# A change to a kernel

A Trainium2 kernel in raw Bass. Each change is traced through the code before it is run; then its result is given, and at the end why.

## The inputs

From the reference program:

~~~python
D_MODEL = 1024
BATCH = 1
SEQ = 1024
DEPTH = 1
D_MIX = 2 * D_MODEL
D_CONV = D_MIX // 2
D_LRU = D_MIX - D_CONV
CONV_GROUPS = 8
LRU_HEADS = 8
LRU_HEAD_DIM = D_LRU // LRU_HEADS
CONV_KERNEL = 31
SHORT_CONV = 4
LRU_C = 8.0
D_IN = 3 * D_CONV + 2 * D_LRU
EPS = 1e-6
GRID_W = 64
CTX_LEN = 256
N_MIXERS = 2
M_HEADS = 4
M_DV = D_MODEL // M_HEADS
M_DK = M_DV // 2
M_CHUNK = 128
M_PROJ = 2 * M_HEADS * M_DK + 2 * M_HEADS * M_DV + 4 * M_HEADS
F_GROUPS = 8
F_GROUP_DIM = D_MODEL // F_GROUPS
FFN_DIM = 2816
CONV_W = 3
_drawn_inputs = setup_inputs
def setup_inputs(seed=0):
    out = dict(first_inputs(seed))
    for name, value in second_inputs(seed + 1).items():
        if name != "x":
            out[name + "_2"] = value
    return out
def setup_inputs(seed=0):
    import zlib
    import numpy as np
    out = dict(_drawn_inputs(seed))
    spreads = {}
    factors = {'dw_b': 3.961,
     'cln_b': 6.651,
     'pw2_b': 3.675,
     'br': 8.0,
     'bi': 5.924,
     'ffn_conv_b_2': 7.823}
    for name, (base, spread) in spreads.items():
        noise = np.random.default_rng([zlib.crc32(name.encode()), seed]).standard_normal(out[name].shape)
        drawn = base * np.exp(spread * noise) if base else spread * noise
        out[name] = __import__('jax').numpy.asarray(drawn.astype(out[name].dtype))
    for name, factor in factors.items():
        out[name] = (out[name] * factor).astype(out[name].dtype)
    return out
~~~

## The kernel

This version passes the check below. Parts that the changes do not touch are left out, as marked.

~~~python
from contextlib import ExitStack
import concourse.bass as bass
from concourse import mybir
F32 = mybir.dt.float32
F32R = mybir.dt.float32r
ALU = mybir.AluOpType
ACT = mybir.ActivationFunctionType
ds = bass.ds
P = 128
EPS = 1e-6
BIG = 1e30
GRID = 64
def block_pair_kernel(nc, A, out):
    x, ctx = A["x"][0], A["ctx_2"][0]
    SEQ, D = x.shape
    CTX = ctx.shape[0]
    KD = D // P
    NT = SEQ // P
    NC = CTX // P
# ... lines 20 to 23 left out
    HEADS, DK, DV = 4, P, D // 4
    ALL = CTX + SEQ
    NCH = ALL // P
    HQ = HEADS * DK
# ... lines 28 to 32 left out
    VW = DV + 1
    O_PAIRS = (HQ // P + KD) // 2
    mod_w, w_in, pw2_w, w_out = A["mod_w"][0], A["w_in"][0], A["pw2_w"][0], A["w_out"][0]
    ada_w, m_in_w, m_out_w = A["ada_w_2"][0], A["m_in_w_2"][0], A["m_out_w_2"][0]
# ... lines 37 to 39 left out
    xT_d = dram("xT_d", [D, SEQ])
    ctxT_d = dram("ctxT_d", [D, CTX])
    cs_d = dram("cs_d", [D, SEQ])
    x2_d = dram("x2_d", [D, SEQ])
# ... lines 44 to 47 left out
    um_d = dram("um_d", [2, NCH, 2 * HEADS, P])
    v_d = dram("v_d", [NCH, P, D])
    act_d = dram("act_d", [FFN, SEQ])
    x3_d = dram("x3_d", [D, SEQ])
# ... lines 52 to 77 left out
    with ExitStack() as ctxs:
# ... lines 79 to 84 left out
        def share(total, *events):
            at_count = 0
            for name, n in events:
                shared[name] = (total, at_count)
                at_count += n
        share("x_high", ("xh_L1", KD), ("xh_G1", KD), ("xh_G2", KD), ("xh_G3", KD), ("xh_c", KD), ("xh_Gx", KD), ("xh_r", NT), ("xh_G6", 2 * KD), ("xh_G7", KF))
        share("x_low", ("xl_L1", KD), ("xl_G1", KD), ("xl_G2", KD), ("xl_G3", KD), ("xl_c", KD), ("xl_Gx", KD), ("xl_r", NT), ("xl_G6", 2 * KD), ("xl_G7", KF))
        share("dve_stage", *((n, 1) for n in ("stage_zero", "pv", "diag", "mod_ok", "pj", "sc_ok", "ln_diag", "n1_ms", "n1_diag", "n1_diag1", "n1_copy", "lf_sb", "rows_sb", "rec_zero", "h_rec0", "h_rec1", "n2_diag0", "n3_diag0", "n2_diag1", "n3_diag1", "n4_diag0", "n4_diag1")))
        share("pe_stage", *((n, 1) for n in ("c_ps", "stage_ps", "r_ps", "ctxT_ps", "mean_ps", "var_ps", "ln_r", "stat1_ps", "n1_r2", "n1_r1", *(f"{n}{h}" for h in range(2) for n in ("n2_ps", "n3_ps")), "n4_ps0", "n4_ps1")))
        share("act_stage", *((n, 1) for n in ("rms", "lam_e", "ctxn", "ln_sd", "n1_sd1", "n1_sd2", "f_e", "n2_sd0", "n3_sd0", "n2_sd1", "n3_sd1", "n4_sd0", "n4_sd1")))
        for a, b, n in (("xsh", "w_ok", KD), ("xsl", "va_ok", KD), ("i_ok", "kw_ok", KD), ("r_ok", "t_ps", KD), ("th_ok", "e_ok", KD),
                        ("m2", "q2_ok", KD), ("mult_ok", "d_ok", KD), ("lx_sb", "s_ps", KD), ("ls_sb", "den_ps", KD), ("a_ok", "num_ps", KD),
                        ("xT_sb", "hs_ok", NT)):
            share(f"{a}_then_{b}", (a, n), (b, 0))
        share("act_rows", ("side_tmp", (SIDE - 1) * (KD - 1)), ("ln_sq", KD), ("sq_ok", KD), ("ysq_ok", 2 * KD), ("zsq_ok", 3 * KD))
        share("dve_rows", ("side_read", KD - 1), ("ln_sub", KD), ("ln_sum", KD - 1), ("ln_t", KD), ("yconv_ok", KD), ("x1_ok", KD),
              ("x2n", KD), ("x2_sb", KD), *((f"{n}{h}", KD) for h in range(2) for n in ("x3_sb", "h2_t")))
        for n in range(4):
            share(f"tile_in{n}", (f"mod_in{n}", 32), (f"ada_in{n}", 16 * KD if n < 3 else 0), (f"late_in{n}", 16 * len(range(n, 4 * KD, 3)) if n < 3 else 0), (f"act_in{n}", 0))
        for s in range(2):
            share(f"cs_tile_in{s}", (f"mod_in{4 + s}", 32), (f"cs_in{s}", 0))
            share(f"res_tile_in{s}", (f"mod_in{6 + s}", 32), (f"res_in{s}", 0))
        for n, name in enumerate(("g_in", "g_high", "g_low")):
            share(f"x_in{n}_then_v_out{n}", (f"x_in{n}", 16), (name, KD * (32 if n == 0 else 1)), (f"v_out{n}", 0))
        share("x_in3_then_v_bias_in", ("x_in3", 16), ("g_used", KD), ("v_bias_in", 0))
        for a, b, n in (("xT_ps", "v_ps", NT), ("h_t", "v_sb", KD)):
            share(f"{a}_then_{b}", (a, n), (b, 0))
        share("c_in_then_lf_out", ("c_in", 16), ("lf_out", 0))
        share("pool_stage", ("msum_zero", 1), ("pads_zero", 1))
        for v in range(2):
            share(f"pair_in{v}", (f"oq_in{v}", 16 * O_PAIRS), (f"q_in{v}", 0))
        for name, n in (("hi", 7), ("lo", 7), ("used", 7)):
            share(f"pair_{name}", (f"oq_{name}", n * O_PAIRS), (f"q_{name}", 0))
        share("pair_weight_sums", ("os_ok", 4 * O_PAIRS), ("s_ok", 0))
        share("pair_bank_sums", ("osum_ok", 7 * O_PAIRS), ("sum_ok", 0))
        share("pair_first_copy", ("opair_copy", O_PAIRS), ("pair_copy", 0))
        share("pair_token_high", ("tk_hi", 3 * KD // 2), ("t3_hi", KD // 2), ("xt_hi", 0))
        share("pair_token_low", ("tk_lo", 3 * KD // 2), ("xt_lo", 0))
        share("pair_token_sums", ("tk_sum", 3 * KD // 2), ("t3_sum", KD // 2), ("t3_lo", KD // 2), ("t23_add", 0))
        def ev(name):
            name = shared.get(name, (name, 0))[0]
            if name not in sems:
                sems[name] = sem(name)
            return sems[name]
# ... lines 129 to 132 left out
        def at(name, n):
            return ev(name), n + (1 if name in BEGIN_AT_ONE else shared.get(name, (name, 0))[1])
        with nc.sbuf_tensor("mod_tiles", [P, 2 * KD, SEQ], F32) as mod_t:
# ... lines 136 to 138 left out
        with nc.sbuf_tensor("ctx_memory", [P, 4 * SEQ], F32) as ctx_mem:
# ... lines 140 to 146 left out
        with nc.sbuf_tensor("combined_tokens", [P, 4, KD // 2, SEQ // 2], F32R) as CT:
# ... lines 148 to 178 left out
        T = [SCR[:, 0:SEQ], SCR[:, VP:VP + SEQ]] + [SCR[:, VP + LP + SEQ * n:VP + LP + SEQ * (n + 1)] for n in range(5)]
# ... lines 180 to 182 left out
        ls_t, sg_t, vc_t, th_t, cs_t = (b2[:, n * D:(n + 1) * D] for n in range(3, 8))
        ada_t = [b2[:, n * D:(n + 1) * D] for n in (3, 6, 7)]
        EARLY, LATE = 2, 4
        ada_acc = [(T[0], T[3]), (T[1], T[6])]
        side_t = [b2[:, n * D:(n + 1) * D] for n in range(3)] + [T[5]] + [b2[:, n * D:(n + 1) * D] for n in range(3)]
        gate_acc = ctx_mem[:, SEQ:2 * SEQ]
        def early_sums(n):
            return n if n <= KD else 2 * n - KD
        side_tmp = (T[4], T[2])
        late_acc = ctx_mem[:, 0:LATE * D]
        late_t = (T[2], T[3], T[5])
        LATE_AFTER = (5, 5, 6, 6, 5, 5)
        lru_out = [b2[:, n * D:(n + 1) * D] for n in (4, 5, 0, 1, 2)] + [T[0], T[1], T[3]]
        sq_t = (T[2], T[3], T[4])
        xsH = XCH[:].rearrange("p k t -> p (k t)")[:, 0:SEQ]
        xsL = XCL[:].rearrange("p k t -> p (k t)")[:, 0:SEQ]
# ... lines 199 to 205 left out
        LATE_PS = PS[2][:, SEQ // 2:SEQ // 2 + LATE * KD]
        cn = B1[:, 4:6, :].rearrange("p a (b t) -> p (a b) t", t=CTX)
        xs_t, r_t, i_t, a_t, msum_t = T[2:7]
        kctx = b1[:, 2 * ALL:2 * ALL + HQ // P * CTX].rearrange("p (h t) -> p h t", t=CTX)
        ctx_t = SCR[:, VP + LP + 3 * SEQ:].rearrange("p (c d) -> p c d", c=NC)
        HALF = SEQ // 2
# ... lines 212 to 218 left out
        H = [strips(mod_t[:, 0:KD, :], n) for n in range(4)] + [halves(ctx_mem[:, SEQ * n:SEQ * (n + 1)]) for n in range(4)]
# ... lines 220 to 273 left out
        def o_column(s):
            return HQ + 2 * P * s if s < K_PAIRS else 2 * HQ + D + 2 * P * (s - K_PAIRS)
# ... lines 276 to 288 left out
        M = []
        for d, flat in enumerate((b1, b2)):
# ... lines 291 to 296 left out
            loaded = [("q", HQ, HEADS), ("k", HQ, HEADS), ("U", HQ, HEADS), ("M", HQ, HEADS), ("va", HEADS * VW, HEADS)]
            n_loaded = sum(n for _, n, _ in loaded)
            m["slots"] = []
            second_slot = (2 * ALL, HQ)[d]
            for slot, (buf, off) in enumerate(((SCR, d * n_loaded), (flat, second_slot))):
                take(buf, off, *loaded)
                m["slots"].append({name: m[name] for name, _, _ in loaded} | {
# ... lines 304 to 316 left out
        def chunk_of(n, d):
            if isinstance(n, int):
                return n if d == 0 else (NC - 1 - n if n < NC else NC + NCH - 1 - n)
            return n if d == 0 else n * -1 + (NC + NCH - 1)
# ... lines 321 to 350 left out
        CX = Product(HQ // P, tiles=HQ // P + 1)
        Q_TILES, QK_TILES = HQ // P, 2 * HQ // P
# ... lines 353 to 360 left out
        K_PAIRS = (QK_TILES - Q_TILES) // 2
        DIRECT = [len(range(n, Q_TILES + 1, 2)) for n in range(2)]
        PAIR = GxG.T % 2
        STORES = [n + O_PAIRS for n in DIRECT]
        v_bias = T[6]
        v_stage = [b1[:, 2 * ALL + LATE * D + HALF * n:2 * ALL + LATE * D + HALF * (n + 1)] for n in range(3)]
# ... lines 367 to 375 left out
        KT_BANK = G5.T % 2
        assert KT_BANK == H_PS[0]
        KT, QK = PS[KT_BANK][:, 0:HQ], PS[1 - KT_BANK][:, 0:HQ]
        DC = [PS[b][:, HALF:HALF + VW] for b in (KT_BANK, 1 - KT_BANK)]
# ... lines 380 to 412 left out
        def bc(a, n):
            return a.rearrange("p (h o) -> p h o", o=1).to_broadcast([a.shape[0], a.shape[1], n])
        def recurrence(eng, prepare, heads, readout=None):
# ... lines 416 to 420 left out
            assert NC == 2 and NT % 2 == 0
# ... lines 422 to 428 left out
        def is_final(x):
# ... lines 430 to 435 stand in the diff
        block = ctxs.enter_context(nc.Block())
        @block.sync
        def _(sp):
# ... lines 439 to 447 left out
            def l1_load(U):
                if U < 2 * KD:
                    unit(U, U % 2, cols_of(w_in, 0, KD, (1 - U % 2) * D + P * (U // 2)))
# ... lines 451 to 453 left out
                unit(U, U % 2, cols_of(w_in, 0, KD, part * D + P * i))
# ... lines 455 to 459 left out
            def ada_load(n):
# ... lines 461 to 463 left out
                w, c = (mod_w, 2 * D) if h == 0 else (ada_w, D * (h - 1))
                sp.dma_start(ada_t[n % 3], w[P * k:P * (k + 1), c:c + D]).then_inc(ev(f"ada_in{n % 3}"), 16)
            for t in range(2 * KD):
                k, c = t % KD, (D, 0)[t // KD]
                sp.dma_start(mod_t[:, t, :], mod_w[P * k:P * (k + 1), c:c + D]).then_inc(ev(f"mod_in{t // 2}"), 16)
            l1_load(0)
            l1_load(1)
            for q in range(KD):
                sp.wait_ge(*at(f"mod_in{q}", 32))
# ... lines 473 to 483 left out
            for U in range(4, 2 * KD):
                l1_load(U)
                for n in range(3 + 4 * (U - 4), min(3 + 4 * (U - 3), (1 + EARLY) * KD)):
# ... lines 487 to 504 left out
            def cs_load(t, s, i):
                sp.wait_ge(*at(f"cs_free{s}", i))
                sp.dma_start(T[s], cs_d[ds(P * t, P), :]).then_inc(ev(f"cs_in{s}"), 16)
            sp.wait_ge(*at("cs_out", 16 * KD))
            sp.wait_ge(*at("xl_G1", KD))
            sp.wait_ge(*at("conv_ok", KD))
            def late_load(n):
                if n == 0:
                    sp.wait_ge(*at("xl_G2", KD))
                elif n >= 3:
                    sp.wait_ge(*at("late_summed", n - 2))
                h, k = divmod(n, KD)
                sp.dma_start(late_t[n % 3], ada_w[P * k:P * (k + 1), D * (EARLY + h):D * (EARLY + h + 1)]).then_inc(ev(f"late_in{n % 3}"), 16)
            n_late = 0
            for t in range(KD):
                unit(G2.U + t, t % 2, cols_of(pw2_w, 0, KD, P * t))
                cs_load(t, t % 2, t // 2)
                for n in range(n_late, n_late + (LATE_AFTER[t - 2] if t >= 2 else 0)):
                    late_load(n)
                    n_late += 1
            for s in range(2):
                unit(G3.U + s, s, cols_of(w_out, 0, KD, s * P))
            sp.wait_ge(*at("ctxT_out", 16))
            sp.wait_ge(*at("xl_G3", KD))
            sp.dma_start(cn, ctxT_d.rearrange("(k p) t -> p k t", p=P)).then_inc(ev("ctx_in"), 16)
# ... lines 530 to 538 left out
            def proj_unit(t):
                slot = (GxG.U + t) % 2
                if t >= V_FIRST:
                    (_, half), u = V_PASSES[(t - V_FIRST) // 4], (t - V_FIRST) % 4
                    rows, c = V_STEP * P * u, 2 * HQ + HALF * half
# ... lines 544 to 547 left out
            def proj_store(e):
                s = e % 2
                sp.wait_ge(*at("proj_sb", e + 1))
                dst, src = (gates_d, stage[s][P - 4 * HEADS:P, :]) if e == 0 else \
                    (qkvo_d[NC:NCH, :, e - 1, :].rearrange("c p t -> p c t"), stage[s][:, CTX:ALL].rearrange("p (c t) -> p c t", t=P))
                sp.dma_start(dst, src).then_inc(ev(f"proj_out{s}"), 16)
# ... lines 554 to 559 left out
            for t in range(CX.n):
                unit(CX.U + t, (CX.U + t) % 2, cols_of(m_in_w, 0, KD, HQ + P * t))
# ... lines 562 to 564 left out
            for c in range(NC):
# ... lines 566 to 580 left out
            sp.wait_ge(*at("kctx_out", 16 * NC))
            sp.dma_start(RI[0:HEADS, :], gates_d[0:HEADS, :]).then_inc(ev("rows_in"), 16)
            sp.dma_start(UN[0][32:32 + HEADS, :], gates_d[2 * HEADS:3 * HEADS, :]).then_inc(ev("rows_in"), 16)
            sp.dma_start(v_bias, A["m_in_b_2"][0][2 * HQ:2 * HQ + D].rearrange("(o n) -> o n", o=1).to_broadcast([P, D])).then_inc(ev("v_bias_in"), 16)
# ... lines 585 to 596 left out
            def rows_store():
                sp.wait_ge(*at("rows_sb", 1))
                for q, (f, b) in enumerate(zip(RQ, UN)):
                    for d, r in enumerate((f[0:HEADS, :], b[32:32 + HEADS, :])):
                        row = (2 * q + d) * HEADS
                        dst, src = (rows_d[row:row + HEADS, :], r) if q < 3 else \
                            (um_d[d][:, (q - 3) * HEADS:(q - 2) * HEADS, :].rearrange("c h t -> h c t"), r.rearrange("h (c t) -> h c t", t=P))
# ... lines 604 to 610 stand in the diff
                sp.dma_start(m["va"][:, :, 0:DV], v_d[c].rearrange("p (h e) -> p h e", h=HEADS)).then_inc(ev(f"chunk_in{d}{slot}"), 16)
                n_rows = 2 * HEADS if outputs else HEADS
                sp.dma_start(m["UM" if outputs else "U"], um_d[d, c, 0:n_rows].rearrange("(o h) t -> o h t", o=1).to_broadcast([P, n_rows, P])).then_inc(ev(f"chunk_in{d}{slot}"), 16)
# ... lines 614 to 633 left out
            def gate_load(n):
                sp.dma_start(by_block(H_GATE[n]), qkvo_d[NC + ORDER[n], :, GATE_ROW // P - KD:GATE_ROW // P, :].rearrange("p (a b) t -> p a b t", a=2)).then_inc(ev(f"o_in{n % 4}"), 16)
            pair_load(0)
            v_store(3)
            for s in range(O_PAIRS):
# ... lines 639 to 641 left out
                        sp.wait_ge(*at(f"v_out{n}", 16 * len(range(n, NCH * 2, 3))))
                    sp.dma_start(ROWS, rows_d[0:NCOL, :]).then_inc(ev("gate_rows_in"), 16)
# ... lines 644 to 662 stand in the diff
                half_unit(t)
            sp.wait_ge(*at("hs_ok", NT))
# ... lines 665 to 700 left out
            def act_load(n):
                if n >= KD + 4:
                    sp.wait_ge(*at("xl_G7", n - 3))
                sp.dma_start(act_in_t[n % 4], act_d[n * P:(n + 1) * P, :]).then_inc(ev(f"act_in{n % 4}"), 16)
# ... lines 705 to 736 left out
        def _(pool):
# ... lines 738 to 744 left out
            nc.gpsimd.memset(avg[:], 1.0 / D).then_inc(step.sem, 1)
# ... lines 746 to 783 left out
            for j in range(KD):
# ... lines 785 to 794 left out
                if j == KD - 3:
                    pool.wait_ge(*at("ada_used", EARLY))
# ... lines 797 to 828 left out
            for u in range(2, KD + 1):
                low(G1.U + u, (G1.U + u) % 2)
                if u == 2:
                    conv_sum(KD - 1)
            low_tiles(G2)
            pool.wait_ge(*at("xl_G2", KD))
            nc.gpsimd.memset(T[4], 0.0).then_inc(ev("ssq_ok"), 1)
            nc.gpsimd.memset(T[6], 0.0).then_inc(ev("ssq_ok"), 1)
            low_tiles(G3)
            low_tiles(CX)
            low_tiles(GxG)
# ... lines 840 to 854 left out
            for q in range(7 * O_PAIRS):
# ... lines 856 to 859 left out
                elif i in (5, 6) and 0 < s < O_PAIRS - 1:
                    for n in range(2 * i - 10, 2 * i - 8):
# ... lines 862 to 874 stand in the diff
                t, q = H[n].rearrange("p a (b e) -> p a b e", b=2), slice(HEADS * n, HEADS * (n + 1))
                tt(t, t, small[:, 5, q].rearrange("p (a b e) -> p a b e", a=2, e=1).to_broadcast([P, 2, 2, DV]), ALU.mult).then_inc(ev("hn_ok"), 1)
# ... lines 877 to 935 left out
            for q in range(LAST_Q):
# ... lines 937 to 940 left out
                elif 6 <= q <= 9:
                    weight_sum(1, q - 6)
                elif i in (5, 6) and 0 < s < PAIRS - 1:
# ... lines 944 to 965 left out
        def _(act):
# ... lines 967 to 1006 left out
            f(small[:, 1, 0:NT + NC], small[:, 0, 0:NT + NC], ACT.Sqrt, scale=1.0 / D, bias=eps[:]).then_inc(ev("rms"), 1)
# ... lines 1008 to 1057 left out
            def side_init(j):
# ... lines 1059 to 1062 left out
                f(side_t[j][:, 0:d], bias.to_broadcast([P, d]), ACT.Copy).then_inc(ev("side_init"), 1)
# ... lines 1064 to 1151 left out
            act.wait_ge(*at("ada_summed", early_sums((1 + EARLY) * KD)))
# ... lines 1153 to 1177 left out
            for k in range(KD):
# ... lines 1179 to 1181 left out
                if k >= 2:
                    act.wait_ge(*at("xl_G2", k - 1))
# ... lines 1184 to 1226 left out
            def proj(e, bias, ctx=False):
# ... lines 1228 to 1230 left out
                act.wait_ge(*at(f"proj_out{s}", 8 * e - 8 * s))
                if ctx:
                    step.sig(f(stage[s][:, 0:CTX], PS[2 + s][:, 0:CTX], ACT.Identity, bias=bias))
                step.sig(f(stage[s][:, CTX:ALL], PS[b][:], ACT.Identity, bias=bias))
                step.wait()
# ... lines 1236 to 1243 stand in the diff
            for t in range(1, Q_TILES + 1):
                if t >= 2:
# ... lines 1246 to 1278 left out
            def o_finish(s, v):
                act.wait_ge(*at("osum_ok", SUMS * s + (4, 7)[v]))
                row = stage[v][:, CTX:ALL]
                if s < K_PAIRS:
                    c = Q_TILES + 2 * s + v
                    step.link(f(row, row, ACT.Identity, bias=pcol("m_in_b", c)))
                else:
                    t = 2 * (s - K_PAIRS) + v
# ... lines 1287 to 1289 left out
                act.dma_start(qkvo_d[NC:NCH, :, c, :].rearrange("c p t -> p c t"), row.rearrange("p (c t) -> p c t", t=P)).then_inc(ev(f"proj_out{v}"), 16)
# ... lines 1291 to 1313 left out
            act.wait_ge(*at("oq_used", 7 * O_PAIRS))
            high_at(G5.U, 0)
# ... lines 1316 to 1324 stand in the diff
                    ins = f(m["M"][:, h, :], m["M"][:, h, :], ACT.Exp, scale=-1.0, bias=gate_col(COLS, 0, n, d)[:, h:h + 1])
                ins.then_inc(ev("e_ok"), 1)
# ... lines 1327 to 1488 left out
            def down_high(g, first, end):
                for k in range(first, end):
# ... lines 1491 to 1493 left out
                    else:
                        act.wait_ge(*at(f"act_in{n % 4}", 16 * (n // 4 - KD // 4 + 1)))
# ... lines 1496 to 1588 left out
        def _(pe):
            mm = nc.tensor.matmul
            def product(ps, w, kc, X, n, ready=None, before=0, release=None, narrow=None):
                XHt, XLt = X
                step_n = min(n, 512)
# ... lines 1594 to 1684 left out
            def scale_tile(k):
                pe.wait_ge(*at(f"mod_in{k // 2}", 32))
# ... lines 1687 to 1697 left out
            for c in range(NC):
# ... lines 1699 to 1709 left out
            def gate_column(step_n):
                if step_n % 2 == 0 and step_n // 2 < KD:
                    c = step_n // 2
                    mm(PS[2][:, 2 * EARLY * KD + c:2 * EARLY * KD + c + 1], gate_acc[:, c * P:(c + 1) * P], ones[:], start=True, stop=True)
            def ada_column(h, step_n):
                if step_n < 2 * KD:
                    n, acc = 2 * KD * h + step_n, ada_acc[h][step_n % 2]
                    c = step_n // 2
                    ins = mm(PS[2][:, n:n + 1], acc[:, c * P:(c + 1) * P], ones[:], start=True, stop=True)
                    if step_n == 2 * KD - 1:
# ... lines 1720 to 1737 left out
            for U in range(2, 2 * KD):
                if U == 9:
                    pe.wait_ge(*at("ada_summed", early_sums((1 + EARLY) * KD)))
# ... lines 1741 to 1767 left out
            for t in range(2, KD):
# ... lines 1769 to 1772 left out
                elif t == KD - 2:
                    pe.wait_ge(*at("ln_sum", KD - 1))
                    token_sums(PS[3], T[5], event="var_ps")
                elif t == KD - 1:
                    pe.wait_ge(*at("ln_diag", 1))
                    stat(PS[3], T[6], event="ln_r")
                b = (G1.T + t) % 2
                tile(G1.U + t, (G1.U + t) % 2, PS[b], taken[b], (G1.T + t) // 2, release="x_used_G1" if t == KD - 1 else None)
            opening(G2, "xl_G2", 3)
            def late_columns(step_n):
                if step_n == 0:
                    pe.wait_ge(*at("late_summed", LATE * KD))
                for c in range(2 * step_n, min(2 * step_n + 2, LATE * KD)):
                    ins = mm(LATE_PS[:, c:c + 1], late_acc[:, c * P:(c + 1) * P], ones[:], start=True, stop=True)
                    if c == LATE * KD - 1:
                        ins.then_inc(ev("late_ps"), 1)
            group(G2, release="x_used_G2", opened=True, narrow=late_columns)
            group(G3, "xl_G3")
# ... lines 1791 to 1818 left out
            def v_block(n, c, U, u):
                if u == 0:
                    if n >= 8:
                        pe.wait_ge(*at("v_sb", n - 7))
                    elif n >= 4:
# ... lines 1824 to 1826 left out
            def v_pass(p, blocks):
                for u in range(4):
# ... lines 1829 to 1831 left out
                    for kk in range(V_STEP):
                        k = V_STEP * u + kk
                        for i, c in enumerate(blocks):
                            if k == 0:
                                v_block(V_BLOCKS * p + i, c, U, u)
                            X_H, X_L, t0 = (XCH, XCL, P * c) if c < NC else (XH, XL, P * (c - NC))
# ... lines 1838 to 1844 left out
            def o_product(s, i):
# ... lines 1846 to 1862 left out
                elif s == 0 and i == 6:
# ... lines 1864 to 1868 left out
            for s in range(O_PAIRS):
# ... lines 1870 to 1873 left out
                        last = nc.tensor.transpose(COLS_BANK[:, NCOL * c:NCOL * (c + 1)], ROWS[:, P * c:P * (c + 1)], ident[0:NCOL, 0:NCOL])
                    last.then_inc(ev("cols_ps"), 1)
# ... lines 1876 to 1884 stand in the diff
                if not is_final(x):
                    if x:
# ... lines 1887 to 1890 left out
                if seq:
# ... lines 1892 to 1894 left out
                        pe.wait_ge(*at("osum_ok", SUMS * O_PAIRS))
                    for h in range(HEADS):
# ... lines 1897 to 1904 stand in the diff
                        pe.wait_ge(*at("num_free", HEADS * (y - 1) + h + 1))
                    mm(num_bank(h), w["p"][:, h, :], m["va"][:, h, :], start=True, stop=False)
                    mm(num_bank(h), w["q2"][:, h, :], w["C"][:, h, :], start=False, stop=True).then_inc(ev("num_ps"), 1)
                def update(h):
# ... lines 1909 to 1913 left out
                    mm(DC[h % 2], w["kw"][:, h, :], m["va"][:, h, :], start=True, stop=True).then_inc(ev("dc_ps"), 1)
# ... lines 1915 to 1932 left out
            def read_transposes(n):
# ... lines 1934 to 1938 left out
                elif n == 1:
                    pe.wait_ge(*at("p_ok", 2 * NT))
                elif n == 2:
                    pe.wait_ge(*at("yT_ok", 1))
                elif n in (3, 4):
# ... lines 1944 to 2003 left out
            for t in range(2, 2 * KD):
# ... lines 2005 to 2009 left out
                elif t == KD + 1:
# ... lines 2011 to 2141 left out
        def _(dve):
# ... lines 2143 to 2166 left out
            def mod_sum(q, n):
                o, k = (T[4], T[0])[q], BY_DVE[q][n]
                t = KD * q + k
                dve.wait_ge(*at(f"mod_in{t // 2}", 32))
# ... lines 2171 to 2280 left out
            def add_product(acc, w, k, v, out=None):
                if k == 0:
                    return V.tensor_scalar(acc, w, CA[:, 0, 2 + v:3 + v], None, ALU.mult)
                return V.scalar_tensor_tensor(out=acc if out is None else out, in0=w, scalar=CA[:, k, 2 + v:3 + v], in1=acc, op0=ALU.mult, op1=ALU.add)
            def gate_sum():
                for n in range(KD):
                    dve.wait_ge(*at(f"ada_in{n % 3}", 16 * (n // 3 + 1)))
# ... lines 2288 to 2293 left out
            def ada_sum(h):
                for k in range(KD):
                    n = KD * (h + 1) + k
                    dve.wait_ge(*at(f"ada_in{n % 3}", 16 * (n // 3 + 1)))
                    for v in range(2):
                        dve.wait_ge(*at("ada_summed", max(early_sums(n) + v - 1, KD)))
                        add_product(PS[2 + v][:], ada_t[n % 3], k, v, ada_acc[h][v] if k == KD - 1 else None).then_inc(ev("ada_summed"), 1)
# ... lines 2301 to 2311 left out
            for h in range(EARLY):
                ada_sum(h)
            dve.wait_ge(*at("ada_summed", early_sums((1 + EARLY) * KD)))
            conv_steps(0, CONV_AT[0])
            dve.wait_ge(*at("ada_used", EARLY))
            step.link(V.tensor_tensor(MOD[:, 2 * KD:3 * KD], PS[2][:, 2 * EARLY * KD:(2 * EARLY + 1) * KD], pvec("mod_b", 3 * KD)[:, 2 * KD:3 * KD], ALU.add))
            step.link(V.tensor_scalar(SC[:, 1, :], MOD[:, 2 * KD:3 * KD], 1.0, None, ALU.add))
            V.tensor_copy(ADA[:, 0:EARLY * KD, :], PS[2][:, 0:2 * EARLY * KD].rearrange("p (c t) -> p c t", t=2)).then_inc(ev("ada_sb"), 1)
# ... lines 2320 to 2344 left out
            ready = EARLY * KD
# ... lines 2346 to 2348 left out
            stt = V.scalar_tensor_tensor
            step.link(stt(out=SC[:, 4, :], in0=ADA[:, KD:2 * KD, 1], scalar=1.0, in1=pvec("pre_mix_g_2", KD), op0=ALU.add, op1=ALU.mult))
            step.link(stt(out=SC[:, 5, :], in0=ADA[:, KD:2 * KD, 0], scalar=1.0, in1=pvec("pre_mix_g_2", KD), op0=ALU.add, op1=ALU.mult))
# ... lines 2352 to 2370 left out
            def ln_low(k):
                dve.wait_ge(*at("xh_G2", k + 1))
                V.tensor_tensor(XL[:, k, :], T[2 + k % 2], XH[:, k, :].bitcast(F32), ALU.subtract).then_inc(ev("xl_G2"), 1)
# ... lines 2374 to 2396 left out
            def g2(t, s, i, ps, tk):
                dve.wait_ge(*at(f"cs_in{s}", 16 * i + 16))
                stt(out=B1[:, ds(t, 1), :].rearrange("p a t -> p (a t)"), in0=ps[:], scalar=pcol("pw2_b", t), in1=T[s],
# ... lines 2400 to 2403 left out
            dve.wait_ge(*at("xl_G2", KD))
            def g2_tile(t):
                b = (G2.T + t) % 2
                dve.wait_ge(unit_used, G2.U + t + 3)
                g2(t, t % 2, t // 2, PS[b], taken[b])
            def late_sums(first, end):
                for n in range(first, end):
                    h, k = divmod(n, KD)
                    dve.wait_ge(*at(f"late_in{n % 3}", 16 * (n // 3 + 1)))
                    add_product(late_acc[:, D * h:D * (h + 1)], late_t[n % 3], k, 0).then_inc(ev("late_summed"), 1)
                    dve.wait_ge(*at("late_summed", n + 1))
            for t in range(KD - 2):
                g2_tile(t)
                late_sums(sum(LATE_AFTER[:t]), sum(LATE_AFTER[:t + 1]))
            def g3_low(first, end):
# ... lines 2419 to 2428 left out
            step.link(stt(out=SC[:, 7, :], in0=ADA[:, 4 * KD:5 * KD, 0], scalar=1.0, in1=pvec("pre_ffn_g_2", KD), op0=ALU.add, op1=ALU.mult))
            step.link(V.tensor_tensor(SC[:, 8, :], ADA[:, 5 * KD:6 * KD, 0], pvec("post_ffn_g_2", KD), ALU.mult))
            def g3(t, s, i, ps, tk):
# ... lines 2432 to 2435 left out
                stt(out=row, in0=T[2], scalar=SC[:, 1, :][:, ds(t, 1)], in1=T[s], op0=ALU.mult, op1=ALU.add).then_inc(ev("x1_ok"), 1)
                dve.wait_ge(*at("x1_ok", t + 1))
                dve.sem_inc(ev(f"res_free{s}"), 1)
            def x1_sums(t, s, i, ps, tk):
# ... lines 2440 to 2443 left out
                stt(out=T[6], in0=T[3], scalar=SC[:, 2, :][:, ds(t, 1)], in1=T[6], op0=ALU.mult, op1=ALU.add).then_inc(ev("ssq_ok"), 1)
# ... lines 2445 to 2463 left out
            step.link(V.tensor_scalar(small[:, 3, 0:2 * NT], small[:, 4, 0:2 * NT], float(D), None, ALU.mult))
            for dst, q, event in ((T[6], 1, "n1_diag"), (T[3], 0, "n1_diag1")):
                V.tensor_tensor(dst.rearrange("p (c t) -> p c t", t=P), ident[:].rearrange("p (o t) -> p o t", o=1).to_broadcast([P, NT, P]),
                                bc(small[:, 3, NT * q:NT * (q + 1)], P), ALU.mult).then_inc(ev(event), 1)
            dve.wait_ge(*at("n1_r2", 1))
            def x_low(k):
                dve.wait_ge(*at("xh_Gx", k + 1))
                stt(out=XL[:, k, :], in0=T[4 + k % 2], scalar=ADA[:, k, 0:1], in1=XH[:, k, :].bitcast(F32), op0=ALU.add, op1=ALU.subtract).then_inc(ev("xl_Gx"), 1)
            for k in range(KD):
                if k >= 2:
                    dve.wait_ge(*at("xl_Gx", k - 1))
                stt(out=T[4 + k % 2], in0=B2[:, k, :], scalar=SC[:, 5, k:k + 1], in1=PS[3][:], op0=ALU.mult, op1=ALU.mult).then_inc(ev("x2n"), 1)
# ... lines 2476 to 2483 left out
            for k in range(KD):
                stt(out=B2[:, k, :], in0=B2[:, k, :], scalar=pcol("final_g", k), in1=T[0], op0=ALU.mult, op1=ALU.mult).then_inc(ev("x2_sb"), 1)
# ... lines 2486 to 2529 left out
            stt(out=LS[:, 0, :], in0=LS[:, 0, :], scalar=0.0, in1=LS[:, 4, :], op0=ALU.min, op1=ALU.subtract).then_inc(ev("lf_sb"), 1)
# ... lines 2531 to 2551 left out
            step.link(V.tensor_tensor(by_chunk(RO), by_chunk(RI), by_chunk(RM)[:, :, P - 1:P].to_broadcast([36, NCH, P]), ALU.subtract))
            step.link(V.tensor_tensor(by_chunk(RZ), bc(mprev[:], P), by_chunk(RM), ALU.subtract))
            def bank_sum_pair(s, n):
                i = (1, 4, 3, 5, 6, 3, 2)[n]
                dve.wait_ge(*at("oq_used", 7 * s + max(i, (1, 4, 4, 5, 6, 6, 6)[n]) + 1))
                if n == 0:
                    dve.wait_ge(*at("opair_copy", s + 1))
                    dve.wait_ge(*at("proj_out0", 16 * (DIRECT[0] + s)))
                else:
                    dve.wait_ge(*at("osum_ok", SUMS * s + (0, 1, 2, 3, 3, 5, 5)[n]))
                if n == 5:
                    dve.wait_ge(*at("proj_out1", 16 * (DIRECT[1] + s)))
# ... lines 2564 to 2602 left out
            def zero_state():
                for d in range(2):
                    step.link(V.memset(M[d]["C"], 0.0))
                    for m in M[d]["slots"]:
                        step.link(V.memset(m["va"][:, :, DV:VW], 1.0))
                dve.sem_inc(ev("rec_zero"), 1)
            for s in range(O_PAIRS):
                for n in range(SUMS if s < O_PAIRS - 1 else 5):
# ... lines 2611 to 2613 left out
                    elif s == O_PAIRS - 1 and n == 1:
                        zero_state()
# ... lines 2616 to 2623 stand in the diff
                if x == 0:
                    for h in range(5, SUMS):
                        bank_sum_pair(O_PAIRS - 1, h)
                if seq:
                    dve.wait_ge(*at("s_ps", y + 1))
                    dve.wait_ge(*at("e_ok", y + 1))
                    V.tensor_tensor(w["p"], QK.rearrange("p (h n) -> p h n", h=HEADS), m["M"], ALU.mult).then_inc(ev("p_ok"), 1)
            def heads(k, slot, d, seq):
                n, x, j, y = indices(k, slot, d)
                final, add = is_final(x), seq and j >= NT // 2
                last = P - 1 if d == 0 else 0
# ... lines 2635 to 2641 stand in the diff
                    for h in range(2):
                        update(h)
                if seq:
# ... lines 2645 to 2648 left out
                    step.link(stt(out=r, in0=DEN, scalar=-1.0, in1=gate_col(ECOL, 0, n, d), op0=ALU.mult, op1=ALU.max))
# ... lines 2650 to 2654 left out
                if add:
# ... lines 2656 to 2658 left out
                    for h in range(HEADS):
                        stt(out=head(q, h), in0=num_bank(h)[:, 0:DV], scalar=rec_t[d][:, h:h + 1], in1=head(q, h),
                            op0=ALU.mult, op1=ALU.add).then_inc(ev("num_free"), 1)
                if not final:
                    dve.wait_ge(*at("c_ok", HEADS * x + HEADS))
                    dve.sem_inc(ev(f"chunk_free{d}"), 1)
# ... lines 2665 to 2671 left out
            def read_norm(n):
# ... lines 2673 to 2678 left out
                V.tensor_tensor(t, t, small[:, 5, q].rearrange("p (a b e) -> p a b e", a=2, e=1).to_broadcast([P, 2, 2, DV]), ALU.mult).then_inc(ev("hn_ok"), 1)
# ... lines 2680 to 2704 left out
            def half_norms(h):
# ... lines 2706 to 2708 left out
                for k in range(KD):
                    y, x3 = part(B1[:, k, :], h), part(B2[:, k, :], h)
                    step.link(V.tensor_tensor(y, y, PS[2][:, HALF:SEQ], ALU.mult))
                    stt(out=x3, in0=y, scalar=SC[:, 6, k:k + 1], in1=x3, op0=ALU.mult, op1=ALU.add).then_inc(ev(f"x3_sb{h}"), 1)
                half_reciprocal("n3", PS[3], part(T[4], 1), h)
                dve.wait_ge(*at(f"x3_sb{h}", KD))
                def h2_low(k):
                    dve.wait_ge(*at("xh_G6", KD * h + k + 1))
                    stt(out=part(XL[:, k, :], h), in0=part(B1[:, k, :], h), scalar=ADA[:, 3 * KD + k, 0:1], in1=part(XH[:, k, :], h).bitcast(F32),
                        op0=ALU.add, op1=ALU.subtract).then_inc(ev("xl_G6"), 1)
                for k in range(KD):
                    stt(out=part(B1[:, k, :], h), in0=part(B2[:, k, :], h), scalar=SC[:, 7, k:k + 1], in1=PS[3][:, HALF:SEQ], op0=ALU.mult, op1=ALU.mult).then_inc(ev(f"h2_t{h}"), 1)
# ... lines 2721 to 2731 left out
            def tok_low(i, k):
# ... lines 2733 to 2737 left out
                elif i == 4:
                    ins = stt(out=L_t[:, k, :], in0=tok(k + HK, 1), scalar=ADA[:, 3 * KD + HK + k, 0:1], in1=high, op0=ALU.add, op1=ALU.subtract)
                else:
                    ins = stt(out=L_t[:, k, :], in0=tok(k, 1), scalar=BD[:, k:k + 1], in1=high, op0=ALU.add, op1=ALU.subtract)
                ins.then_inc(ev("xt_lo"), 1)
            def conv_sides(c, n):
# ... lines 2744 to 2746 left out
                def sides(g, t):
                    step.link(stt(out=rows(t)[:, :, 1:GRID], in0=rows(g)[:, :, 0:GRID - 1], scalar=pcol("ffn_conv_w", c),
# ... lines 2749 to 2880 left out
~~~

## The check

Each version is built for the chip and then run in the instruction-level simulator with its race detector on. The run must end, and the outputs must be finite and agree with the reference within bounds. A version can fail by a data race, a semaphore race, a deadlock, NaN or inf, wrong values, a read of memory that it has not written, or a refusal by the build. The simulator fills memory that was never written with NaN and refuses most reads of bytes that still belong to an earlier tile.

## Change 1, to the kernel above

~~~diff
--- before.py
+++ after.py
@@ -430,6 +430,17 @@
             return isinstance(x, int) and x >= 2 * NCH - 2
         def place_of(j, d):
             return ORDER.index(j if d == 0 else NT - 1 - j)
+        def slot_of(n):
+            return 0 if n == 0 else (n + 1) % 2
+        def loaded(n):
+            return 64 * (n >= 0) + 48 * ((n - 1) // 2) if slot_of(n) == 0 else 48 * (n // 2)
+        CONTEXT_U = [ctx_mem[:, HQ * d:HQ * (d + 1)].rearrange("p (h t) -> p h t", h=HEADS) for d in range(2)]
+        def chunk(n, d):
+            if n == 1:
+                return M[1 - d]["slots"][0] | {"U": CONTEXT_U[d]}
+            return M[d]["slots"][slot_of(n)]
+        def landed_chunk(n, d):
+            return at(f"chunk_in{1 - d if n == 1 else d}{slot_of(n)}", loaded(0 if n == 1 else n))
         def indices(k, slot, d):
             n, x = 2 * k + slot, 4 * k + (2 * slot + d)
             return n, x, n + -NC, x + -2 * NC
@@ -604,7 +615,10 @@
                         sp.dma_start(dst, src).then_inc(ev("rows_out"), 16)
             def chunk_load(n, d, slot, outputs=True):
                 m = M[d]["slots"][slot]
-                if n >= 2:
+                if n == 3:
+                    for other in range(2):
+                        sp.wait_ge(*at(f"chunk_free{other}", 2))
+                elif n > 3:
                     sp.wait_ge(*at(f"chunk_free{d}", n - 1))
                 c = chunk_of(n, d)
                 sp.dma_start(m["qk" if outputs else "k"], qkvo_d[c, :, 0 if outputs else Q_TILES:QK_TILES, :]).then_inc(ev(f"chunk_in{d}{slot}"), 16)
@@ -644,19 +658,20 @@
                 elif s == 2:
                     for d in range(2):
                         chunk_load(0, d, 0, False)
-                    chunk_load(1, 0, 1, False)
+                    for o in range(2):
+                        sp.wait_ge(*at(f"proj_out{o}", 16 * (DIRECT[o] + K_PAIRS)))
+                    chunk_load(2, 0, 1)
             sp.wait_ge(*at("oq_used", 7 * (O_PAIRS - 1) + 4))
-            chunk_load(1, 1, 1, False)
-            for s in range(2):
-                sp.wait_ge(*at(f"proj_out{s}", 16 * (DIRECT[s] + K_PAIRS)))
-            for n in range(2, 4):
-                for d in range(2):
-                    chunk_load(n, d, n % 2)
+            for d in range(2):
+                sp.dma_start(CONTEXT_U[d], um_d[d, chunk_of(1, d), 0:HEADS].rearrange("(o h) t -> o h t", o=1).to_broadcast([P, HEADS, P])).then_inc(ev(f"chunk_in{1 - d}0"), 16)
+            chunk_load(2, 1, 1)
+            for d in range(2):
+                chunk_load(3, d, slot_of(3))
             for s in range(2):
                 sp.wait_ge(*at(f"proj_out{s}", 16 * STORES[s]))
             for n in range(4, NCH):
                 for d in range(2):
-                    chunk_load(n, d, n % 2)
+                    chunk_load(n, d, slot_of(n))
                 if n > 4 and n - 5 < 4:
                     gate_load(n - 5)
             for t in range(2, 4):
@@ -862,13 +877,13 @@
                         o_weight_sum(s + 1, n)
             low(G5.U, G5.U % 2)
             def q2(j, d, slot):
-                m = M[d]["slots"][slot]
+                m = chunk(j + NC, d)
                 pool.wait_ge(*at("w_ok", 2 * j + (2 * NC + d + 1)))
                 pool.wait_ge(*at("dc_ps", HEADS * 2 * j + HEADS * (2 * NC + d - 1)))
                 tt(M[d]["q2"], m["q"], m["U"], ALU.mult).then_inc(ev("q2_ok"), 1)
             def masked(j, d, slot):
-                M_t = M[d]["slots"][slot]["M"]
-                pool.wait_ge(*at(f"chunk_in{d}{slot}", 48 * ((j + NC) // 2) + 48))
+                M_t = chunk(j + NC, d)["M"]
+                pool.wait_ge(*landed_chunk(j + NC, d))
                 tt(M_t, M_t, mask[d][:].rearrange("p (o t) -> p o t", o=1).to_broadcast([P, HEADS, P]), ALU.add).then_inc(ev("d_ok"), 1)
             def read_norm(n):
                 pool.wait_ge(*at(f"h_rec{n // 2}", 1))
@@ -1236,8 +1251,8 @@
                 act.sem_inc(taken[b], 1)
                 act.sem_inc(ev("proj_sb"), 1)
             def context_weights(n, d):
-                U = M[d]["slots"][n]["U"]
-                act.wait_ge(*at(f"chunk_in{d}{n}", 48))
+                U = chunk(n, d)["U"]
+                act.wait_ge(*landed_chunk(n, d))
                 f(U, U, ACT.Exp).then_inc(ev("w_ok"), 1)
             high_at(GxG.U + 2, 0)
             proj(0, pcol("gate_b"), True)
@@ -1316,9 +1331,9 @@
             def weights(k, slot, d, seq):
                 if not seq:
                     return
-                m = M[d]["slots"][slot]
                 n, x, j, y = indices(k, slot, d)
-                act.wait_ge(*at(f"chunk_in{d}{slot}", 48 * k + 48))
+                m = chunk(n, d)
+                act.wait_ge(*landed_chunk(n, d))
                 f(m["U"], m["U"], ACT.Exp).then_inc(ev("w_ok"), 1)
                 act.wait_ge(*at("d_ok", y + 1))
                 for h in range(HEADS):
@@ -1876,9 +1891,9 @@
                 for i in range(7):
                     o_product(s, i)
             def scores(k, slot, d, seq):
-                m = M[d]["slots"][slot]
                 n, x, j, y = indices(k, slot, d)
-                pe.wait_ge(*at(f"chunk_in{d}{slot}", 48 * k + 48))
+                m = chunk(n, d)
+                pe.wait_ge(*landed_chunk(n, d))
                 if x == 0:
                     pe.wait_ge(*at("cols_sb", 1))
                     pe.wait_ge(*at("osum_ok", SUMS * (O_PAIRS - 1) + 4))
@@ -1897,8 +1912,8 @@
                         last = mm(QK[:, h * P:(h + 1) * P], m["k"][:, h, :], m["q"][:, h, :], start=True, stop=True)
                     last.then_inc(ev("s_ps"), 1)
             def heads(k, slot, d, seq):
-                m, w = M[d]["slots"][slot], M[d]
                 n, x, j, y = indices(k, slot, d)
+                m, w = chunk(n, d), M[d]
                 final = is_final(x)
                 def outputs(h):
                     if y:
@@ -2616,8 +2631,8 @@
             dve.wait_ge(*at("ecol", 1))
             step.link(V.tensor_scalar(ECOL[:, :, 0:2 * HEADS], ECOL[:, :, 0:2 * HEADS], float(DK) ** 0.5, None, ALU.mult))
             def weigh(k, slot, d, seq):
-                m, w = M[d]["slots"][slot], M[d]
                 n, x, j, y = indices(k, slot, d)
+                m, w = chunk(n, d), M[d]
                 if not is_final(x):
                     dve.wait_ge(*at("t_ps", x + 1))
                     V.tensor_tensor(w["kw"], KT.rearrange("p (h n) -> p h n", h=HEADS), bc(gate_col(ECOL, 1, n, d), P), ALU.mult).then_inc(ev("kw_ok"), 1)
@@ -2635,7 +2650,7 @@
                 def update(h):
                     dve.wait_ge(*at("dc_ps", HEADS * x + (h + 1)))
                     C = M[d]["C"][:, h, :]
-                    stt(out=C, in0=C, scalar=M[d]["slots"][slot]["U"][:, h, last:last + 1], in1=DC[h % 2],
+                    stt(out=C, in0=C, scalar=chunk(n, d)["U"][:, h, last:last + 1], in1=DC[h % 2],
                         op0=ALU.mult, op1=ALU.add).then_inc(ev("c_ok"), 1)
                 if not final:
                     dve.wait_ge(*at("w_ok", x + 1))
~~~

### Trace

1. The diff, hunk by hunk.
 - Helpers `slot_of`, `loaded`, `CONTEXT_U` (1024 columns at the front of `ctx_mem`), `chunk` and `landed_chunk` are added.
 - `chunk_load`: chunk 3 waits for both `chunk_free` semaphores at 2; later chunks wait for their own at n-1.
 - SP loop: chunk 1 is no longer loaded, chunk 2 of d=0 loads at s == 2 behind `proj_out`, two `CONTEXT_U` DMAs are added, and slots come from `slot_of`.
 - Pool `q2` and `masked`, ACT `context_weights` and `weights`, PE `scores` and `heads`, and DVE `weigh` and `update` take buffers from `chunk`; `masked`, `context_weights`, `weights` and `scores` take waits from `landed_chunk`.

2. Sharing of context tiles. `chunk_of(0, 0)` = 0 and `chunk_of(1, 0)` = 1; with NC = 2, `chunk_of(0, 1)` = 1 and `chunk_of(1, 1)` = 0. So chunk 1 of d is the DRAM chunk that 1-d holds as its chunk 0. The `k` and `va` of `M[1 - d]["slots"][0]` are the right bytes. `U` depends on d and comes separately from `um_d[d, chunk_of(1, d)]`. Shape: HEADS rows of P, 512 columns, matching HQ = 512. The values are correct.

3. Slots: `slot_of` gives 0, 0, 1, 0, 1, 0 for n = 0 to 5, up to slot 1 for n = 8 and slot 0 for n = 9 (NCH = 10). Chunk 1 uses the other direction's slot 0, so nothing of its own is loaded in slot 0 before chunk 3.

4. Increments on `chunk_in{d}0`. `chunk_load(0, d, 0, False)` issues three DMAs of +16: `k`, `va`, then `U`. The DMA for `CONTEXT_U[1-d]` adds 16 to `chunk_in{d}0`. Total after the context: 64. Chunk 3 brings 112, chunk 5 brings 160, chunk 9 brings 256. On `chunk_in{d}1`, chunk 2 brings 48, chunk 4 brings 96, chunk 8 brings 192.

5. Thresholds from `loaded`, slot 1: n = 2 gives 48*1 = 48, n = 4 gives 96, n = 8 gives 192. These agree with the totals.

6. Thresholds from `loaded`, slot 0: `64 * (n >= 0) + 48 * ((n - 1) // 2)`. n = 3 gives 64 + 48*1 = 112, n = 5 gives 160, n = 9 gives 256; all agree. n = 0: Python floors, so (0 - 1) // 2 = -1, and the result is 64 - 48 = 16. Chunk 1 maps to `loaded(0)` as well, hence also 16. The removed code waited for 48 here.

7. Does some other wait cover the missing 32 or 48 counts? `context_weights(n, d)` has `act.wait_ge(*landed_chunk(n, d))` directly before `f(U, U, ACT.Exp)`. For n = 0 that wait is `chunk_in{d}0 >= 16`, while `U` is the third of three DMAs on that semaphore. For n = 1 the wait is `chunk_in{1-d}0 >= 16`, while `CONTEXT_U[d]` is a fourth DMA, issued after `oq_used` reaches 7*(O_PAIRS-1)+4. PE `scores` for x = 0 has the same 16; its further waits, `cols_sb` and `osum_ok`, concern other data. Among printed lines nothing ties ACT to the arrival of `U`. The prefix for `chunk_in` in `at` would add at most 1 through `BEGIN_AT_ONE`, whose contents are left out; 17 is no better.

8. Does SP issue order help? The Trainium skill's DMA page states that completion is not FIFO per issuing engine, and that two DMAs in flight on one semaphore can together fill a count before the first has landed. SP issues the three DMAs with nothing between them, so by the wait's own count 16 could be met by `k`, `va`, `U` or partial counts of several. The wait by itself identifies none of them. The subsequent `Exp` reads and rewrites `U` in place while its DMA may still write: a data race follows from the same wait.

9. Reuse of slot 0 by chunk 3. Chunk 3 of d overwrites a slot read by chunk 0 of d and by chunk 1 of 1-d. `chunk_free{d}` is raised once per non-final chunk after `c_ok` reaches HEADS*x + HEADS; 2 in both directions means that chunks 0 and 1 are done in both. Score and update reads of those tiles precede it. Closed by the loop over `other`.

10. Reuse of slot 1: chunk 4 waits for `chunk_free{d}` at 3, so chunk 2 is done. Chunk 5 waits for 4, so chunk 3 is done. Both hold.

11. Early full load of chunk 2 at s == 2. K_PAIRS = (8-4)/2 = 2, so `proj_out` at 16*(DIRECT + 2) means the stores of pairs 0 and 1, exactly the k rows, have landed. Could the wait block SP for ever? Those pairs precede s == 2; the exact load position in the loop is left out, so no cycle is shown. Bytes: slot 1 of d=0 begins at `b1` column 2*ALL and the loaded part takes 4*512 + 4*257 = 3076 columns; `v_stage` begins at 2*ALL + 4096. They are disjoint. `kctx` lies in the front 1024 columns and `kctx_out` is waited for earlier on SP.

12. `CONTEXT_U` in `ctx_mem`: `late_acc` used these columns, with its sums read by PE long before. `H[4]` lies in the same columns; its first later writer stands partly in left-out lines, so nothing is concluded. The operands are SBUF F32 tiles, legal for ACT, DVE and PE.

13. Forecast. The certain fault is the threshold 16 for chunks 0 and 1 of both directions, where the full arrival is 48 or 64. It is met at the first context wait, before the `Exp` touches `U`: a wait that different in-flight DMA increments can satisfy. The data race on `U` is its consequence and the next candidate; the rest of the schedule counts correctly. A semaphore race is forecast, with a data race as the alternative report.

Verdict before the run: it fails with a semaphore race (chance of passing: 4 in 100).

### Result

The version failed with a data race.

~~~text
RaceCondition: Single-core race (core 0)
READ(ctx_memory) without proper synchronization with prior op WRITE(ctx_memory) that updates chunk_in10 to 64, but this READ only waited on chunk_in10 >= 48. The prior op is SDMA packets on HWDGE queue of SP (qSPDynamicHW) engines 0,1,2,3,4,5,6,7,8,9,10,11,12,13,14,15 (#305 on engine 0).
Prior Instruction I-674 :  SP DMACopy wait:S[pair_used]>=39 out=[dt.float32@ctx_memory_set:[[4096, 128], [1, 512]]] in=[dt.float32@um_d_set+1024:[[0, 128], [1, 512]]] queue=qSPDynamicHW mode=Copy oob_is_err=True cce_op=AluOpType.bypass single_packet=False ant_dge_precooked=True  update:S[chunk_in10]+=16
Current Instruction I-3803 : ACT Activation wait:S[chunk_in10]>=16 out=[dt.float32@ctx_memory_set:[[4096, 128], [1, 512]]] in=[dt.float32@ctx_memory_set:[[4096, 128], [1, 512]], 0, 1, 0] func=ActivationFunctionType.Exp  update:S[xsh_then_w_ok]++1
~~~

## Trying a fix

Step 7 found it: `loaded(0)` gives the 16 that I-3803 waits for, while I-674 brings `chunk_in10` to 64. Chunk 1 needs 64 and chunk 0 needs 48. SP must also order the `CONTEXT_U` increment behind those 48, if its wait for `oq_used` does not already do so; chunk 0 then needs no later load.

~~~diff
--- before.py
+++ after.py
@@ -434,5 +434,5 @@
             return 0 if n == 0 else (n + 1) % 2
         def loaded(n):
-            return 64 * (n >= 0) + 48 * ((n - 1) // 2) if slot_of(n) == 0 else 48 * (n // 2)
+            return 64 - 16 * (n == 0) + 48 * (n // 2) if slot_of(n) == 0 else 48 * (n // 2)
         CONTEXT_U = [ctx_mem[:, HQ * d:HQ * (d + 1)].rearrange("p (h t) -> p h t", h=HEADS) for d in range(2)]
         def chunk(n, d):
@@ -441,5 +441,5 @@
             return M[d]["slots"][slot_of(n)]
         def landed_chunk(n, d):
-            return at(f"chunk_in{1 - d if n == 1 else d}{slot_of(n)}", loaded(0 if n == 1 else n))
+            return at(f"chunk_in{1 - d if n == 1 else d}{slot_of(n)}", loaded(n))
         def indices(k, slot, d):
             n, x = 2 * k + slot, 4 * k + (2 * slot + d)
@@ -664,4 +664,5 @@
             sp.wait_ge(*at("oq_used", 7 * (O_PAIRS - 1) + 4))
             for d in range(2):
+                sp.wait_ge(*at(f"chunk_in{1 - d}0", 48))
                 sp.dma_start(CONTEXT_U[d], um_d[d, chunk_of(1, d), 0:HEADS].rearrange("(o h) t -> o h t", o=1).to_broadcast([P, HEADS, P])).then_inc(ev(f"chunk_in{1 - d}0"), 16)
             chunk_load(2, 1, 1)
~~~

Chunks 0, 1, 3, 5 and 9 now wait for 48, 64, 112, 160 and 256, the totals of step 4. The fourth increment follows the 48 that chunk 0 counts, so that wait stays exact. SP waits only for loads it issued at `s == 2`, so no cycle is added. The remaining risk is a fault hidden behind this one, most likely a later use of the `ctx_mem` columns or the early load of chunk 2. Chance of passing: 80 in 100.

The patched version passed the check.

The pass confirms that the 48 and 64 thresholds and the SP wait together remove the reported fault; the patched version was not run on a chip. It cures the fault. "SP must also order" is too strong: a separate semaphore for `CONTEXT_U` would also keep 48 exact. SP issues neither `CONTEXT_U` load, nor anything after it, before the chunk 0 loads it waits for have landed.

## Why change 1 failed

The rule is from the Trainium skill's page "DMA: Bandwidth & Descriptors": only the full count shows that the data has landed. Before the change, chunk 1 had its own slot and a wait for 48, the total of its own three loads. An increment that a wait leaves uncounted is safe if ordered after the wait or after the counted ones; the added SP wait gives the second order.

A chip would be exposed too: `Exp` could take stale bytes, or the DMA could overwrite its result.

The trace in hindsight. Step 13 went wrong, in its ranking. Steps 6 to 8 had the flooring, the low threshold and the unordered `U`, and step 8 already said "a data race follows". Step 13 then took "a wait that different in-flight DMA increments can satisfy" as what the checker reports first, without testing it. The message shows the data race: `f(U, U, ACT.Exp)` touches the DMA's target, and the 48 it is credited with is below that DMA's own total of 64.

Step 13 also named chunks 0 and 1 of both directions. The message shows only n = 1, d = 0, and credits that read with 48 where the instruction prints 16; what raised the figure is not printed. The threshold for n = 0 is short of the 48 of its own three loads, but the failing run did not report it.

Step 7 gave 48 or 64 as the full arrival but did not ask whether 48 stays exact with a fourth DMA on the same semaphore. By step 8's rule its early engine increments could fill that count while `U` is still landing, unless they are ordered. In the patched version SP waits for the first three loads before it issues the fourth.

To carry over. When a helper computes DMA semaphore thresholds, evaluate it at its smallest index, floor division of negatives included, and compare it with the total after the DMA that writes the tile read. If it falls short and no other wait orders the read after that DMA, name the unordered read and write as a fault; the wait is a fault of its own if different in-flight increments can still satisfy it. Then check that any DMA a wait leaves uncounted on that semaphore is ordered after the wait or after the counted ones.
